# A change to a kernel

A Trainium2 kernel in Tile. Each change is traced through the code before it is run; then its result is given, and at the end why.

## The inputs

From the reference program:

~~~python
D_MODEL = 1024
BATCH = 1
SEQ = 512
DEPTH = 2
CHUNK = 64
N_BRANCH = 4
BRANCH_WIDTH = D_MODEL // N_BRANCH
RET_HEADS = 4
RET_DV = BRANCH_WIDTH // RET_HEADS
RET_DK = RET_DV // 2
ATT_HEADS = 4
ATT_DH = BRANCH_WIDTH // ATT_HEADS
ATT_LEFT_CHUNKS = 8
ATT_MAX_REL = 128
GLA_HEADS = 4
GLA_DV = BRANCH_WIDTH // GLA_HEADS
GLA_DK = GLA_DV // 2
GLA_GATE_RANK = 16
GLA_GATE_TAU = 16.0
S5_GROUP = 16
S5_GROUPS = BRANCH_WIDTH // S5_GROUP
S5_STATE = 64
D_FF = ((8 * D_MODEL // 3 + 255) // 256) * 256
DEEPNORM_ALPHA = (2.0 * DEPTH) ** 0.25
DEEPNORM_BETA = (8.0 * DEPTH) ** -0.25
LN_EPS = 1e-5
IN_SIZES = (
    RET_HEADS * RET_DK, RET_HEADS * RET_DK, RET_HEADS * RET_DV, RET_HEADS * RET_DV,
    ATT_HEADS * ATT_DH, ATT_HEADS * ATT_DH, ATT_HEADS * ATT_DH,
    GLA_HEADS * GLA_DK, GLA_HEADS * GLA_DK, GLA_HEADS * GLA_DV, GLA_HEADS * GLA_DV,
    GLA_GATE_RANK,
    BRANCH_WIDTH,
)
IN_WIDTH = sum(IN_SIZES)
~~~

The reference program's inputs, by name, type and shape:

~~~text
x: float32 [1, 512, 1024]
w_in: float32 [2, 1024, 2576]
gla_w_a: float32 [2, 16, 128]
gla_b_a: float32 [2, 128]
att_rel_bias: float32 [2, 4, 257]
s5_lambda_re: float32 [2, 16, 64]
s5_lambda_im: float32 [2, 16, 64]
s5_log_dt: float32 [2, 16]
s5_b_re: float32 [2, 16, 64, 16]
s5_b_im: float32 [2, 16, 64, 16]
s5_c_re: float32 [2, 16, 16, 64]
s5_c_im: float32 [2, 16, 16, 64]
s5_d: float32 [2, 256]
s5_w_glu: float32 [2, 256, 256]
s5_b_glu: float32 [2, 256]
w_gate: float32 [2, 4, 1024, 1024]
b_gate: float32 [2, 4, 1024]
w_branch: float32 [2, 4, 256, 1024]
w_out: float32 [2, 1024, 1024]
ln1_g: float32 [2, 1024]
ln1_b: float32 [2, 1024]
w_ffn_gate: float32 [2, 1024, 2816]
w_ffn_up: float32 [2, 1024, 2816]
w_ffn_down: float32 [2, 2816, 1024]
ln2_g: float32 [2, 1024]
ln2_b: float32 [2, 1024]
~~~

## The kernel

This version passes the check below.

~~~python
import math
from contextlib import ExitStack
import numpy as np
import concourse.bass as bass
import concourse.tile as tile
from concourse import mybir
from concourse._compat import with_exitstack
F32 = mybir.dt.float32
F32R = mybir.dt.float32r
AF = mybir.ActivationFunctionType
ALU = mybir.AluOpType
AX = mybir.AxisListType
P = 128
S = 512
D = 1024
L = 2
NB = 4
CH = 64
NF = 22
DFF = NF * P
ALPHA = (2.0 * L) ** 0.25
EPS = 1e-5
TWO_PI = 2.0 * math.pi
MAGIC = 12582912.0
C_ID, C_PERM, C_M, C_MASK, C_IND, C_HALF = 0, 128, 256, 384, 640, 642
C_N = 644
S_BG, S_D, S_BGLU, S_LR, S_LI, S_LDT, S_FAR = 0, 32, 34, 36, 44, 52, 60
S_LN = 64
S_N = 96
BUFS = {"a": 49, "sg": 6, "acc": 8}
PARAM = dict(LAG=2, AHEAD=4, N1=6, N2=9, N3=9, G1=4, G2=8, G3=8, G4=8)
def bc(ap, shape):
    return ap.broadcast_to(shape)
@with_exitstack
def trunk_kernel(ctx: ExitStack, tc: tile.TileContext, xn, xt, wt, w2, wbr, wo, wgu, wdn,
                 cst, rot, dtab, par, nbias, wa, sb, sc, wglu, lng, lnb, out):
    LAG, AHEAD, N1, N2, N3, G1, G2, G3, G4 = (
        PARAM[k] for k in ("LAG", "AHEAD", "N1", "N2", "N3", "G1", "G2", "G3", "G4"))
    nc = tc.nc
    V, G, A, T, SP = nc.vector, nc.gpsimd, nc.scalar, nc.tensor, nc.sync
    def pool(name, bufs, **kw):
        return ctx.enter_context(tc.tile_pool(name=name, bufs=bufs, **kw))
    cp = pool("cp", 1)
    wp = pool("wp", 3)
    sm = pool("sm", 2)
    ap_ = pool("ap", 49)
    psm = pool("psm", 3, space=bass.MemoryType.PSUM)
    psx = pool("psx", 5, space=bass.MemoryType.PSUM)
    dr = pool("dr", 1, space=bass.MemoryType.DRAM)
    uid = [0]
    def nm(s):
        uid[0] += 1
        return f"{s}{uid[0]}"
    def slot(s, dt=F32, tag="a"):
        n = nm(s)
        return ap_.tile([P, 512], dt, tag=tag, name=n, bufs=BUFS[tag])
    def mm_ps(s):
        n = nm(s)
        return psm.tile([P, 512], F32, tag="mm", name=n)
    def mx_ps(s):
        n = nm(s)
        return psx.tile([P, 512], F32, tag="mx", name=n)
    def split(h, l, src):
        A.copy(h, src)
        V.tensor_tensor(l, src, h.bitcast(F32), ALU.subtract)
    def split_slots(s, src, tags=("a", "a")):
        h, l = slot(s + "h", F32R, tags[0]), slot(s + "l", F32R, tags[1])
        split(h, l, src)
        return h, l
    def three(pairs):
        (ah, al), (bh, bl) = pairs
        return ((ah, bh), (ah, bl), (al, bh))
    XH = cp.tile([P, 8, S], F32R, name="XH")
    XL = cp.tile([P, 8, S], F32R, name="XL")
    def load_x(k):
        r = slot("xr")
        SP.dma_start(r, xt[:, k, :])
        split(XH[:, k, :], XL[:, k, :], r)
    ct = cp.tile([P, C_N], F32, name="ct")
    pt = cp.tile([P, L, S_N], F32, name="pt")
    ident = ct[:, C_ID:C_ID + P]
    perm = ct[:, C_PERM:C_PERM + P]
    mlat = ct[:, C_M:C_M + P]
    mask = ct[:, C_MASK:C_MASK + 256]
    ind = ct[:, C_IND:C_IND + 2]
    mhalf = ct[:, C_HALF:C_HALF + 1]
    hb = cp.tile([P, L, 36], F32, name="hb")
    NJ = 8 * L
    mag = cp.tile([P, NJ], F32, name="mag")
    cfr = cp.tile([P, NJ], F32, name="cfr")
    cfi = cp.tile([P, NJ], F32, name="cfi")
    EAr = cp.tile([P, NJ, 16], F32, name="EAr")
    EAi = cp.tile([P, NJ, 16], F32, name="EAi")
    EBr = cp.tile([P, NJ, 32], F32, name="EBr")
    EBi = cp.tile([P, NJ, 32], F32, name="EBi")
    def s5_constants():
        SP.dma_start(ct, cst)
        SP.dma_start(pt, par)
        G.tensor_scalar(hb, pt[:, :, 0:36], 0.5, None, ALU.mult)
        def tt(o, a, b, op):
            V.tensor_tensor(o, a, b, op)
        def t16(s):
            n = nm(s)
            return cp.tile([P, NJ], F32, name=n)
        lr, li, dt = t16("lr"), t16("li"), t16("dt")
        for l in range(L):
            o = slice(8 * l, 8 * l + 8)
            V.tensor_copy(lr[:, o], pt[:, l, S_LR:S_LR + 8])
            V.tensor_copy(li[:, o], pt[:, l, S_LI:S_LI + 8])
            A.activation(dt[:, o], pt[:, l, S_LDT:S_LDT + 8], AF.Exp)
        ld, th = t16("ld"), t16("th")
        tt(ld, lr, dt, ALU.mult)
        tt(th, li, dt, ALU.mult)
        A.activation(mag, ld, AF.Exp)
        n9 = 9 * NJ
        w = [slot("s5w") for _ in range(3)]
        thk, kf, kh, sn, t1, pr, pi = (w[i // 3][:, n9 * (i % 3):n9 * (i % 3) + n9] for i in range(7))
        for k in range(9):
            V.tensor_scalar(thk[:, NJ * k:NJ * k + NJ], th, float(2 ** k), None, ALU.mult)
        V.tensor_scalar(kf, thk, 1.0 / TWO_PI, None, ALU.mult)
        V.tensor_scalar(kf, kf, MAGIC, None, ALU.add)
        V.tensor_scalar(kf, kf, -MAGIC, None, ALU.add)
        V.tensor_scalar(kh, kf, MAGIC * 4096.0, None, ALU.add)
        V.tensor_scalar(kh, kh, -MAGIC * 4096.0, None, ALU.add)
        tt(kf, kf, kh, ALU.subtract)
        c1 = 6.28125
        c2 = float(np.float32(np.round((TWO_PI - c1) * 2 ** 21) / 2 ** 21))
        c3 = float(np.float32(TWO_PI - c1 - c2))
        for c in (c1, c2, c3):
            for kk in (kh, kf):
                V.scalar_tensor_tensor(thk, kk, -c, thk, ALU.mult, ALU.add)
        V.tensor_scalar(thk, thk, 3.1415925, -3.1415925, ALU.min, ALU.max)
        A.activation(pi, thk, AF.Sin)
        A.activation(sn, thk, AF.Sin, scale=0.5)
        tt(t1, sn, sn, ALU.mult)
        V.tensor_scalar(pr, t1, -2.0, 1.0, ALU.mult, ALU.add)
        nr, ni, den = t16("nr"), t16("ni"), t16("den")
        a1 = t1[:, 0:NJ]
        tt(nr, mag, pr[:, 0:NJ], ALU.mult)
        V.tensor_scalar(nr, nr, -1.0, None, ALU.add)
        tt(ni, mag, pi[:, 0:NJ], ALU.mult)
        tt(den, lr, lr, ALU.mult)
        tt(a1, li, li, ALU.mult)
        tt(den, den, a1, ALU.add)
        V.reciprocal(den, den)
        tt(cfr, nr, lr, ALU.mult)
        tt(a1, ni, li, ALU.mult)
        tt(cfr, cfr, a1, ALU.add)
        tt(cfr, cfr, den, ALU.mult)
        tt(cfi, ni, lr, ALU.mult)
        tt(a1, nr, li, ALU.mult)
        tt(cfi, cfi, a1, ALU.subtract)
        tt(cfi, cfi, den, ALU.mult)
        u = slot("s5u")
        for (er, ei, k0, lv) in ((EBr, EBi, 0, 5), (EAr, EAi, 5, 4)):
            G.memset(er[:, :, 0:1], 1.0)
            G.memset(ei[:, :, 0:1], 0.0)
            for k in range(lv):
                n = 2 ** k
                sh = [P, NJ, n]
                c = bc(pr[:, NJ * (k0 + k):NJ * (k0 + k + 1)].unsqueeze(2), sh)
                s = bc(pi[:, NJ * (k0 + k):NJ * (k0 + k + 1)].unsqueeze(2), sh)
                uu = u[:, 0:NJ * n].rearrange("p (j n) -> p j n", n=n)
                G.tensor_tensor(uu, ei[:, :, 0:n], s, ALU.mult)
                G.tensor_tensor(er[:, :, n:2 * n], er[:, :, 0:n], c, ALU.mult)
                G.tensor_tensor(er[:, :, n:2 * n], er[:, :, n:2 * n], uu, ALU.subtract)
                G.tensor_tensor(uu, ei[:, :, 0:n], c, ALU.mult)
                G.tensor_tensor(ei[:, :, n:2 * n], er[:, :, 0:n], s, ALU.mult)
                G.tensor_tensor(ei[:, :, n:2 * n], ei[:, :, n:2 * n], uu, ALU.add)
    esp = dr.tile([NJ, 2, P, 512], F32, name="esp")
    def s5_table(jj):
        v3 = lambda a: a.rearrange("p (a b) -> p a b", b=32)
        s3 = [P, 16, 32]
        er, ei, tm, tn = slot("er"), slot("ei"), slot("et"), slot("et")
        ar, ai = (bc(x[:, jj, :].unsqueeze(2), s3) for x in (EAr, EAi))
        br_, bi_ = (bc(x[:, jj:jj + 1, :], s3) for x in (EBr, EBi))
        G.tensor_tensor(v3(er), ar, br_, ALU.mult)
        G.tensor_tensor(v3(tm), ai, bi_, ALU.mult)
        G.tensor_tensor(er, er, tm, ALU.subtract)
        SP.dma_start(esp[jj, 0], er)
        G.tensor_tensor(v3(ei), ar, bi_, ALU.mult)
        G.tensor_tensor(v3(tn), ai, br_, ALU.mult)
        G.tensor_tensor(ei, ei, tn, ALU.add)
        SP.dma_start(esp[jj, 1], ei)
    def wload(src, n=1024):
        r = wp.tile([P, 1024], F32, tag="wr", name=nm("wr"))
        SP.dma_start(r[:, :n], src)
        h = wp.tile([P, 1024], F32R, tag="wh", name=nm("wh"))
        l = wp.tile([P, 1024], F32R, tag="wl", name=nm("wl"))
        with tc.high_priority():
            split(h[:, :n], l[:, :n], r[:, :n])
        return h, l
    def gemm_t(src, s, late=None):
        return gemm_ts([src], s, late)[0]
    def gemm_ts(srcs, s, late=None):
        wl = [wload(x) for x in srcs]
        pss = [mm_ps(s) for _ in srcs]
        for (t0, t1) in (((0, 384), (384, S)) if late else ((0, S),)):
            if t0:
                late()
            for (h, l), ps in zip(wl, pss):
                n = 0
                for w, xx in ((h, XH), (h, XL), (l, XH)):
                    for k in range(8):
                        T.matmul(ps[:, t0:t1], w[:, P * k:P * k + P], xx[:, k, t0:t1],
                                 start=(n == 0), stop=(n == 23))
                        n += 1
        return pss
    def gemm_n(srcs, width, pre=None, late=None):
        pss = [mm_ps("gn") for _ in range(3)] + [mx_ps("gn")]
        ws = []
        def prod(c, t):
            h, l = ws[c]
            for kk in range(2):
                k = 2 * c + kk
                for j, (xx, w) in enumerate(((XH, h), (XL, h), (XH, l))):
                    T.matmul(pss[t][:, :width], xx[:, k, P * t:P * t + P],
                             w[:, kk * width:(kk + 1) * width],
                             start=(k == 0 and j == 0), stop=(k == 7 and j == 2))
        for c in range(4):
            if pre:
                pre(2 * c)
                pre(2 * c + 1)
            ws.append(wload(srcs[c], 2 * width))
            for t in range(3 if late and c < 3 else 4):
                prod(c, t)
            if late and c == 2:
                late()
                for c_ in range(3):
                    prod(c_, 3)
        return pss
    def layer_norm(l, w_, xh, pss, gt, bt, t, last):
        st = sm.tile([P, 2, 6], F32, tag="st", name=nm("st"))
        mv = sm.tile([P, 2], F32, tag="mv", name=nm("mv"))
        ve = sm.tile([P, 1], F32, tag="ve", name=nm("ve"))
        rs = sm.tile([P, 1], F32, tag="rs", name=nm("rs"))
        for h in range(2):
            V.scalar_tensor_tensor(xh[h], xh[h], ALPHA, pss[h], ALU.mult, ALU.add)
            V.bn_stats(st[:, h, :], xh[h])
        V.bn_aggr(mv, st)
        V.tensor_scalar(ve, mv[:, 1:2], EPS, None, ALU.add)
        G.tensor_tensor(rs, ve, mhalf, ALU.pow)
        for h in range(2):
            o = slice(512 * h, 512 * h + 512)
            V.tensor_scalar(xh[h], xh[h], mv[:, 0:1], rs, ALU.subtract, ALU.mult)
            if last:
                V.tensor_tensor(xh[h], xh[h], gt[h], ALU.mult)
                V.tensor_tensor(xh[h], xh[h], bt[h], ALU.add)
                SP.dma_start(out[P * t:P * t + P, o], xh[h])
        def rest():
            tp = [mx_ps("tp") for _ in range(2)]
            xf = [slot("xf") for _ in range(2)]
            for h in range(2):
                for k in range(4):
                    cols = slice(P * k, P * k + P)
                    T.transpose(tp[h][:, cols], xh[h][:, cols], ident)
            for h in range(2):
                for k in range(4):
                    cols = slice(P * k, P * k + P)
                    o = S_LN + 16 * w_ + 4 * h + k
                    g, b = pt[:, l, o:o + 1], pt[:, l, o + 8:o + 9]
                    if h:
                        V.tensor_scalar(xf[h][:, cols], tp[h][:, cols], g, b, ALU.mult, ALU.add)
                    else:
                        A.activation(xf[h][:, cols], tp[h][:, cols], AF.Identity, bias=b, scale=g)
            for h in range(2):
                split(XH[:, 4 * h:4 * h + 4, P * t:P * t + P], XL[:, 4 * h:4 * h + 4, P * t:P * t + P],
                      xf[h].rearrange("p (k c) -> p k c", c=P))
                G.tensor_tensor(xh[h], xh[h], gt[h], ALU.mult)
                G.tensor_tensor(xh[h], xh[h], bt[h], ALU.add)
        return rest
    def proj_ln(l, w_, lh, ll, nk, wsrc, kl, xh, gt, bt, last):
        pss = [[(mm_ps if 2 * t + h < 3 else mx_ps)("pj") for h in range(2)] for t in range(4)]
        ws = {}
        def prod(k, t, halves=(0, 1)):
            h_, l_ = ws[k]
            for j, (a, w) in enumerate(((lh[k], h_), (ll[k], h_), (lh[k], l_))):
                for h in halves:
                    T.matmul(pss[t][h], a[:, P * t:P * t + P], w[:, 512 * h:512 * h + 512],
                             start=(k == 0 and j == 0), stop=(k == nk - 1 and j == 2))
        for k in range(nk - kl):
            ws[k] = wload(wsrc[k])
            for t in range(4):
                prod(k, t)
        for k in range(nk - kl, nk):
            ws[k] = wload(wsrc[k])
        rest = None
        for t in range(4):
            for h in range(2):
                for k in range(nk - kl, nk):
                    prod(k, t, (h,))
            if rest and not last:
                rest()
            rest = layer_norm(l, w_, xh[t], pss[t], gt, bt, t, last)
        return rest
    def ln_params(l, which):
        r = []
        for s, src in (("lg", lng), ("lb", lnb)):
            r.append([slot(s), slot(s)])
            for h in range(2):
                SP.dma_start(r[-1][h], bc(src[l, which][None, 512 * h:512 * h + 512], [P, 512]))
        return r
    def silu_of(ps):
        t, s = slot("st"), slot("sg")
        A.activation(t, ps, AF.Tanh, scale=0.5)
        V.scalar_tensor_tensor(s, t, 1.0, ps, ALU.add, ALU.mult)
        return s
    def head_norm(src, o):
        src3, o3, sh = (x.rearrange("p (a e) -> p a e", e=64) if x is not None else [P, 8, 64]
                        for x in (src, o, None))
        m = sm.tile([P, 8], F32, tag="hm", name=nm("hm"))
        v = sm.tile([P, 8], F32, tag="hv", name=nm("hv"))
        r = sm.tile([P, 8], F32, tag="hr", name=nm("hr"))
        q = slot("hq")
        V.tensor_reduce(m, src3, axis=AX.X, op=ALU.add)
        V.scalar_tensor_tensor(o3, bc(m.unsqueeze(2), sh), -1.0 / 64, src3, ALU.mult, ALU.add)
        A.activation(q, o, AF.Square)
        V.tensor_reduce(v, q.rearrange("p (a e) -> p a e", e=64), axis=AX.X, op=ALU.add)
        V.tensor_scalar(v, v, 1.0 / 64, EPS, ALU.mult, ALU.add)
        G.tensor_tensor(r, v, bc(mhalf, [P, 8]), ALU.pow)
        V.tensor_tensor(o3, o3, bc(r.unsqueeze(2), sh), ALU.mult)
        yield
    def attention(l, q, k, v, br):
        far = pt[:, l, S_FAR:S_FAR + 4]
        nbs, brs_, pr = [], [], {}
        for p in range(2):
            nb = slot("nb")
            nbs.append(nb.rearrange("p (e c) -> p e c", e=2))
            SP.dma_start(nbs[p], nbias[l, :, 2 * p:2 * p + 2, :])
            brs_.append((slot("brh", F32R), slot("brl", F32R)))
        yield
        def scores(h, t):
            p, e = h // 2, h % 2
            rw = slice(64 * e, 64 * e + 64)
            w = P * (t + 1)
            ps = mx_ps("as")
            for j, (a, b) in enumerate(three((q[p], k[p]))):
                T.matmul(ps[:, :w], a[rw, P * t:P * t + P], b[rw, 0:w],
                         start=(j == 0), stop=(j == 2))
            x = slot("pp")
            lo = max(0, P * (t - 1))
            V.scalar_tensor_tensor(x[:, lo:w], ps[:, lo:w], 0.125,
                                   nbs[p][:, e, 256 - (w - lo):256], ALU.mult, ALU.add)
            if lo:
                A.activation(x[:, :lo], ps[:, :lo], AF.Identity, bias=far[:, h:h + 1], scale=0.125)
            m = sm.tile([P, 1], F32, tag="am", name=nm("am"), bufs=4)
            s = sm.tile([P, 1], F32, tag="as", name=nm("as"), bufs=4)
            V.tensor_reduce(m, x[:, :w], axis=AX.X, op=ALU.max, negate=True)
            A.activation(x[:, :w], x[:, :w], AF.Exp, bias=m, accum_out=s)
            V.reciprocal(s, s)
            V.tensor_scalar(x[:, :w], x[:, :w], s, None, ALU.mult)
            pr[h, t] = x
        def transposed(h, s_):
            w = S - P * s_
            ps = mx_ps("at")
            for t in range(s_, 4):
                T.transpose(ps[:, P * (t - s_):P * (t - s_) + P],
                            pr[h, t][:, P * s_:P * s_ + P], ident)
            h_, l_ = slot("pth", F32R), slot("ptl", F32R)
            split(h_[:, :w], l_[:, :w], ps[:, :w])
            return h_[:, :w], l_[:, :w]
        for t in range(4):
            scores(0, t)
            yield
        for h in range(4):
            p, e = h // 2, h % 2
            rw = slice(64 * e, 64 * e + 64)
            po, prev = mx_ps("ao"), None
            for s_ in range(5):
                cur = transposed(h, s_) if s_ < 4 else None
                if s_ < 4:
                    yield
                    if h < 3:
                        scores(h + 1, s_)
                        yield
                if prev:
                    for j, (a, b) in enumerate(three((v[s_ - 1], prev))):
                        T.matmul(po[:, P * (s_ - 1):S], a[:, P * p:P * p + P], b,
                                 start=(s_ == 1 and j == 0), stop=(s_ == 4 and j == 2))
                    yield
                prev = cur
            split(brs_[p][0][rw, :], brs_[p][1][rw, :], po[rw, :])
            br[p] = brs_[p]
            yield
    def rotary(ps, ctab, stab):
        f = slot("rf")
        A.copy(f, ps)
        sw = mx_ps("rs")
        T.matmul(sw, perm, f, start=True, stop=True)
        a, b = slot("ra"), slot("rb")
        V.tensor_tensor(b, sw, stab, ALU.mult)
        V.tensor_tensor(a, f, ctab, ALU.mult)
        V.tensor_tensor(a, a, b, ALU.add)
        return split_slots("rq", a)
    def spread(hl, order):
        x = dr.tile([3, P, 512], F32, name=nm("spr"))
        for i in range(3):
            SP.dma_start(x[i], hl[order[i]].bitcast(F32))
        return x
    def stack(x, r0):
        r, y = slot("skr"), slot("stk", F32R)
        SP.dma_start(r[0:96, :], x[:, r0:r0 + 32, :])
        A.copy(y[0:96, :], r[0:96, :])
        return y
    def retention(q, k, v, gate2, br):
        dt = slot("dt")
        SP.dma_start(dt, dtab)
        qs, ks = {}, {}
        for h in range(4):
            qs[h], ks[h] = stack(q, 32 * h), stack(k, 32 * h)
        yield
        def scores(h, s_):
            w = S - P * s_
            ps = mx_ps("rs")
            T.matmul(ps[:, :w], ks[h][0:96, P * s_:P * s_ + P], qs[h][0:96, P * s_:S],
                     start=True, stop=True)
            f = slot("rsf")
            V.tensor_tensor(f[:, 0:P], ps[:, 0:P], dt[:, P * h:P * h + P], ALU.mult)
            sh, sl = slot("rsh", F32R), slot("rsl", F32R)
            split(sh[:, 0:P], sl[:, 0:P], f[:, 0:P])
            if s_ < 3:
                split(sh[:, P:w], sl[:, P:w], ps[:, P:w])
            st[h, s_] = sh[:, :w], sl[:, :w]
        st, todo = {}, [(h, s_) for h in range(4) for s_ in range(4)]
        for _ in range(2):
            scores(*todo.pop(0))
            yield
        for p in range(2):
            ot = slot("ot")
            for e in range(2):
                h = 2 * p + e
                po = mx_ps("ro")
                for s_ in range(4):
                    if todo:
                        scores(*todo.pop(0))
                        yield
                    for j, (a, b) in enumerate(three((v[s_], st.pop((h, s_))))):
                        T.matmul(po[:, P * s_:S], a[:, P * p:P * p + P], b,
                                 start=(s_ == 0 and j == 0), stop=(s_ == 3 and j == 2))
                    yield
                A.copy(ot[64 * e:64 * e + 64, :], po[64 * e:64 * e + 64, :])
                yield
            ps = mx_ps("rn")
            for t in range(4):
                T.transpose(ps[:, P * t:P * t + P], ot[:, P * t:P * t + P], ident)
            o = slot("ro")
            yield from head_norm(ps, o)
            ps = mx_ps("hn")
            for t in range(4):
                T.transpose(ps[:, P * t:P * t + P], o[:, P * t:P * t + P], ident)
            f = slot("hf")
            V.scalar_tensor_tensor(f, ps, 0.5, gate2[p], ALU.mult, ALU.mult)
            br[p] = split_slots("br", f)
            yield
    def gla_in(pss):
        gk, gv = slot("gk"), []
        ga = sm.tile([P, 4, 32], F32, tag="ga", name=nm("ga"))
        G.memset(ga[:, :, 16:32], 1.0)
        for t in range(4):
            A.copy(gk[:, P * t:P * t + P], pss[t][:, 0:P])
            A.copy(ga[:, t, 0:16], pss[t][:, 384:400])
            g = slot("gv", F32R)
            split(g[:, 0:256], g[:, 256:512], pss[t][:, 128:384])
            gv.append(g)
        return gk, ga, gv
    def gla(l, gk, ga, gv, qf, gate2, br):
        wa_t = slot("wa")
        SP.dma_start(wa_t[0:32, 0:P], wa[l])
        yield
        ps = mx_ps("ga")
        for t in range(4):
            T.transpose(ps[0:32, P * t:P * t + P], ga[:, t, :], ident)
        gat = slot("gat")
        A.copy(gat[0:32, :], ps[0:32, :])
        q = []
        for e in range(2):
            h, l_ = slot("qh", F32R), slot("ql", F32R)
            v4 = [a.rearrange("p (t e c) -> p t e c", e=2, c=64) for a in (h, l_, qf)]
            G.memset(v4[0][:, :, 1 - e, :].bitcast(F32), 0.0)
            G.memset(v4[1][:, :, 1 - e, :].bitcast(F32), 0.0)
            split(v4[0][:, :, e, :], v4[1][:, :, e, :], v4[2][:, :, e, :])
            q.append((h, l_))
        yield
        z = mx_ps("gz")
        for t in range(4):
            T.matmul(z[:, P * t:P * t + P], gat[0:32, P * t:P * t + P], wa_t[0:32, 0:P],
                     start=True, stop=True)
        e, la = slot("ge"), slot("la")
        A.activation(e, z, AF.Abs)
        A.activation(e, e, AF.Exp, scale=-1.0)
        A.activation(e, e, AF.Ln, bias=1.0)
        V.scalar_tensor_tensor(la, z, 0.0, e, ALU.min, ALU.subtract)
        yield
        ps = mx_ps("gs")
        T.matmul(ps, mlat, la, start=True, stop=True)
        A.activation(e, ps, AF.Exp)
        V.tensor_tensor(e, e, gk, ALU.mult)
        ps = mx_ps("gl")
        for t in range(4):
            T.matmul(ps[:, 2 * t:2 * t + 2], la[:, P * t:P * t + P], ind, start=True, stop=True)
        gc = sm.tile([P, 8], F32, tag="gc", name=nm("gc"))
        A.activation(gc, ps[:, 0:8], AF.Exp)
        kdh = split_slots("kd", e)
        yield
        o, po, prev, sts = [], None, None, {}
        for t in range(5):
            if t < 4:
                s = slot("gs")
                for e_ in range(2):
                    c = 2 * t + e_
                    rw = slice(64 * e_, 64 * e_ + 64)
                    ps = mx_ps("gu")
                    for j, (a, b0) in enumerate(((kdh[0], 0), (kdh[0], 256), (kdh[1], 0))):
                        T.matmul(ps[:, 0:256], a[rw, P * t:P * t + P], gv[t][rw, b0:b0 + 256],
                                 start=(j == 0), stop=(j == 2))
                    cur = s[:, 256 * e_:256 * e_ + 256]
                    V.tensor_tensor(cur, ps[:, 0:256], mask, ALU.mult)
                    if prev is not None:
                        V.scalar_tensor_tensor(cur, prev, gc[:, c:c + 1], cur, ALU.mult, ALU.add)
                    prev = cur
                sts[t] = split_slots("gs", s)
                yield
            if t > 0:
                u = t - 1
                if u % 2 == 0:
                    po = mx_ps("go")
                n = 0
                for e_ in range(2):
                    cols = slice(256 * e_, 256 * e_ + 256)
                    for a, b in three((q[e_], sts[u])):
                        T.matmul(po[:, 256 * (u % 2):256 * (u % 2) + 256], a[:, P * u:P * u + P],
                                 b[:, cols], start=(n == 0), stop=(n == 5))
                        n += 1
                yield
                if u % 2:
                    f = slot("go")
                    yield from head_norm(po, f)
                    o.append(f)
        for p in range(2):
            ps = mx_ps("hn")
            for t in range(4):
                c = 256 * (t % 2) + P * p
                T.transpose(ps[:, P * t:P * t + P], o[t // 2][:, c:c + P], ident)
            f = slot("hf")
            V.scalar_tensor_tensor(f, ps, 0.5, gate2[p], ALU.mult, ALU.mult)
            br[p] = split_slots("br", f)
            yield
    def s5(l, us, uspr, br):
        bst = []
        for c in range(4):
            r, b = slot("sbr"), slot("sbs", F32R)
            SP.dma_start(r[0:96, :], sb[l, :, 512 * c:512 * c + 512])
            A.copy(b[0:96, :], r[0:96, :])
            V.tensor_tensor(b[64:96, :], r[64:96, :], b[64:96, :].bitcast(F32), ALU.subtract)
            bst.append(b)
        c_f, cc, t_ = slot("scf"), slot("scc"), slot("sct")
        SP.dma_start(c_f, sc[l])
        sh3 = [P, 8, 32]
        cv = lambda a, i: a.rearrange("p (i j c) -> p i j c", i=2, c=32)[:, i]
        fr = bc(cfr[:, 8 * l:8 * l + 8].unsqueeze(2), sh3)
        fi = bc(cfi[:, 8 * l:8 * l + 8].unsqueeze(2), sh3)
        G.tensor_tensor(cv(cc, 0), cv(c_f, 0), fr, ALU.mult)
        G.tensor_tensor(cv(t_, 0), cv(c_f, 1), fi, ALU.mult)
        G.tensor_tensor(cv(cc, 0), cv(cc, 0), cv(t_, 0), ALU.subtract)
        G.tensor_tensor(cv(cc, 1), cv(c_f, 0), fi, ALU.mult)
        G.tensor_tensor(cv(t_, 1), cv(c_f, 1), fr, ALU.mult)
        V.scalar_tensor_tensor(cv(cc, 1), cv(cc, 1), -1.0, cv(t_, 1), ALU.mult, ALU.subtract)
        yield
        yg, tabs, xs, py, ust = [], {}, {}, {}, {}
        def load_table(j):
            ust[j] = stack(uspr[j // 4], 32 * (j % 4))
            tabs[j] = (slot("er"), slot("ei"))
            for x in range(2):
                SP.dma_start(tabs[j][x], esp[8 * l + j, x])
        def inputs(j):
            u0, g0 = 32 * (j % 4), j // 4
            cpd = slot("cpd", F32R)
            G.memset(cpd.bitcast(F32), 0.0)
            cp4 = cpd.rearrange("p (s i c) -> p s i c", s=2, i=2)
            csrc = cc.rearrange("p (i j c) -> p i j c", i=2, c=32)[:, :, j]
            split(cp4[:, 0, :, u0:u0 + 32], cp4[:, 1, :, u0:u0 + 32], csrc)
            vv = []
            u = ust.pop(j)
            for i in range(2):
                ps = mx_ps("sv")
                c0 = 256 * (j % 2) + P * i
                T.matmul(ps, bst[j // 2][0:96, c0:c0 + P], u[0:96, :], start=True, stop=True)
                vv.append(ps)
            er, ei = tabs[j]
            m1, m2, m3, m4 = (slot("sm") for _ in range(4))
            V.tensor_tensor(m1, vv[0], er, ALU.mult)
            V.tensor_tensor(m4, vv[0], ei, ALU.mult)
            V.tensor_tensor(m2, vv[1], ei, ALU.mult)
            V.tensor_tensor(m3, vv[1], er, ALU.mult)
            V.tensor_tensor(m1, m1, m2, ALU.add)
            V.tensor_tensor(m3, m3, m4, ALU.subtract)
            return cp4, m1, m2, m3, m4
        def states(j, cp4, m1, m2, m3, m4):
            er, ei = tabs.pop(j)
            mg = bc(mag[:, 8 * l + j:8 * l + j + 1], [P, 512])
            V.tensor_tensor_scan(m2, mg, m1, 0.0, ALU.mult, ALU.add)
            V.tensor_tensor_scan(m4, mg, m3, 0.0, ALU.mult, ALU.add)
            V.tensor_tensor(m1, er, m2, ALU.mult)
            V.tensor_tensor(m3, ei, m4, ALU.mult)
            V.tensor_tensor(m1, m1, m3, ALU.subtract)
            V.tensor_tensor(m3, er, m4, ALU.mult)
            V.tensor_tensor(er, ei, m2, ALU.mult)
            V.tensor_tensor(m3, m3, er, ALU.add)
            xs[j] = cp4, split_slots("xr", m1), split_slots("xi", m3)
        def outputs(j):
            g0 = j // 4
            if j % 4 == 0:
                py[g0] = mx_ps("sy")
            cp4, xr, xi = xs.pop(j)
            for i, xx in enumerate((xr, xi)):
                for n, (a, b) in enumerate(three(((0, 1), xx))):
                    T.matmul(py[g0], cp4[:, a, i, :], b, start=(j % 4 == 0 and i == 0 and n == 0),
                             stop=(j % 4 == 3 and i == 1 and n == 2))
            if j % 4 == 3:
                y, q, th = slot("sy"), slot("sq"), slot("sth")
                d = pt[:, l, S_D + g0:S_D + g0 + 1]
                for u, z in ((us[g0][1], py[g0]), (us[g0][0], y)):
                    V.scalar_tensor_tensor(y, u.bitcast(F32), d, z, ALU.mult, ALU.add)
                A.activation(q, y, AF.Square)
                V.tensor_scalar(q, q, 0.044715, 1.0, ALU.mult, ALU.add)
                V.tensor_tensor(q, q, y, ALU.mult)
                A.activation(th, q, AF.Tanh, scale=math.sqrt(2.0 / math.pi))
                V.scalar_tensor_tensor(y, th, 1.0, y, ALU.add, ALU.mult)
                yg.append((y, split_slots("yg", y)))
        load_table(0)
        for j in range(8 + LAG):
            if j < 7:
                load_table(j + 1)
            if j < 8:
                m = inputs(j)
                yield
                states(j, *m)
                yield
            if j >= LAG:
                outputs(j - LAG)
                yield
            if j == 7:
                wg = slot("swg")
                SP.dma_start(wg, wglu[l])
            if j == 8:
                wgh = split_slots("swg", wg)
        for p in range(2):
            ps = mx_ps("sg")
            n = 0
            for k in range(2):
                for a, b in three((wgh, yg[k][1])):
                    c0 = 256 * k + P * p
                    T.matmul(ps, a[:, c0:c0 + P], b, start=(n == 0), stop=(n == 5))
                    n += 1
            th, f = slot("sth"), slot("sf")
            A.activation(th, ps, AF.Tanh, bias=hb[:, l, S_BGLU + p:S_BGLU + p + 1], scale=0.25)
            V.scalar_tensor_tensor(th, th, 1.0, yg[p][0], ALU.add, ALU.mult)
            V.tensor_scalar(f, th, 0.25, None, ALU.mult)
            br[p] = split_slots("br", f)
            yield
    def gate_stream(l, order, brs, mix):
        sgs, bws, acc = {}, {}, [None] * 8
        def gate(bi, i):
            pg = gemm_t(wt[l, 13 + 8 * bi + i], "pg")
            sgs[bi, i] = slot("sg", tag="sg")
            A.activation(sgs[bi, i], pg, AF.Tanh, bias=hb[:, l, 8 * bi + i:8 * bi + i + 1], scale=0.5)
        def load(bi, c):
            bws[bi, c] = slot("bwr")
            SP.dma_start(bws[bi, c], wbr[l, bi, c])
        def branch(bi, i, first, last):
            sg = sgs.pop((bi, i))
            pb = mm_ps("pb")
            n = 0
            for k in range(2):
                for a, b in three((bws[bi, i // 2], brs[bi][k])):
                    c0 = 256 * (i % 2) + P * k
                    T.matmul(pb, a[:, c0:c0 + P], b, start=(n == 0), stop=(n == 5))
                    n += 1
            if first:
                acc[i] = slot("acc", tag="acc")
                V.scalar_tensor_tensor(acc[i], sg, 1.0, pb, ALU.add, ALU.mult)
            else:
                V.scalar_tensor_tensor(sg, sg, 1.0, pb, ALU.add, ALU.mult)
                G.tensor_tensor(acc[i], acc[i], sg, ALU.add)
            if last:
                h, l_ = slot("mh", F32R), slot("ml", F32R)
                A.activation(h, acc[i], AF.Copy, scale=0.5)
                V.scalar_tensor_tensor(l_, acc[i], 0.5, h.bitcast(F32), ALU.mult, ALU.subtract)
                mix.append((h, l_))
        todo = [(bi, i) for bi in order for i in range(8)]
        for k in range(len(todo) + AHEAD):
            if k < len(todo):
                gate(*todo[k])
            j = k - AHEAD + 3
            if 0 <= j < len(todo) and j % 2 == 0:
                load(todo[j][0], todo[j][1] // 2)
            j = k - AHEAD + 1
            if 0 <= j < len(todo) and j % 2 == 0:
                c = (todo[j][0], todo[j][1] // 2)
                bws[c] = split_slots("bw", bws[c])
            if k >= AHEAD:
                branch(*todo[k - AHEAD], k - AHEAD < 8, k - AHEAD >= 24)
            yield
    def run(*gens):
        lists = [[g, n, 0, True] for g, n in gens]
        k = 0
        while any(x[3] for x in lists):
            live = [x for x in lists if x[3]]
            x = min(live, key=lambda y: (y[2] + 1) / y[1])
            x[2] += 1
            try:
                next(x[0])
            except StopIteration:
                x[3] = False
            k += 1
    def chain(*gens):
        for g in gens:
            yield from g
    xsp = dr.tile([S, D], F32, name="xsp")
    rest = None
    for l in range(L):
        tt_ = lambda i, s: gemm_t(wt[l, i], s)
        pv = gemm_n(w2[l, 0], 512, load_x if l == 0 else None, rest)
        if l > 0:
            for t in range(4):
                for h in range(2):
                    SP.dma_start(xsp[P * t:P * t + P, 512 * h:512 * h + 512], xh[t][h])
        vr, va = [], []
        for t in range(4):
            for c, v in enumerate((vr, va)):
                x = slot("v", F32R)
                split(x[:, 0:256], x[:, 256:512], pv[t][:, 256 * c:256 * c + 256])
                v.append((x[:, 0:256], x[:, 256:512]))
        su, uspr = [], []
        for i in range(2):
            ps = tt_(11 + i, "su")
            su.append(split_slots("u", ps))
            uspr.append(spread(su[i], (0, 1, 0)))
        if l == 0:
            s5_constants()
        aq = [split_slots("aq", tt_(4 + i, "aq")) for i in range(2)]
        ak = [split_slots("ak", tt_(6 + i, "ak")) for i in range(2)]
        brs = [[None, None] for _ in range(4)]
        mix = []
        rd = {}
        def ret_proj():
            tabs = []
            for i in range(4):
                tabs.append(slot("rot"))
                SP.dma_start(tabs[i], rot[i])
            rd["q"] = spread(rotary(tt_(0, "rq"), *tabs[0:2]), (0, 1, 0))
            yield
            rd["k"] = spread(rotary(tt_(1, "rk"), *tabs[2:4]), (0, 0, 1))
            yield
            rd["g"] = []
            for i in range(2):
                rd["g"].append(silu_of(tt_(2 + i, "rg")))
                yield
        def gla_proj():
            rd["kv"] = gla_in(gemm_n(w2[l, 1], 400))
            yield
            rd["gq"] = slot("gq")
            A.activation(rd["gq"], tt_(8, "gq"), AF.Copy, scale=32.0 ** -0.5)
            yield
            rd["gg"] = []
            for i in range(2):
                rd["gg"].append(silu_of(tt_(9 + i, "gr")))
                yield
        g_s5 = s5(l, su, uspr, brs[3])
        g_gate = gate_stream(l, (1, 0, 2, 3), brs, mix)
        def tables():
            for j in range(8):
                s5_table(j)
                yield
        if l == 0:
            run((tables(), 8))
        run((attention(l, aq, ak, va, brs[1]), 54), (ret_proj(), 4), (_take(g_gate, G1), G1),
            (_take(g_s5, N1), N1))
        run((retention(rd["q"], rd["k"], vr, rd["g"], brs[0]), 43), (_take(g_gate, G2), G2),
            (gla_proj(), 4), (_take(g_s5, N2), N2))
        run((gla(l, *rd["kv"], rd["gq"], rd["gg"], brs[2]), 18), (_take(g_gate, G3), G3),
            (_take(g_s5, N3), N3))
        run((g_s5, 30 - N1 - N2 - N3), (_take(g_gate, G4), G4))
        xh = [[slot("x") for _ in range(2)] for _ in range(4)]
        for t in range(4):
            for h in range(2):
                src = xn if l == 0 else xsp
                SP.dma_start(xh[t][h], src[P * t:P * t + P, 512 * h:512 * h + 512])
        gt, bt = ln_params(l, 0)
        run((g_gate, 8))
        rest = proj_ln(l, 0, [m[0] for m in mix], [m[1] for m in mix], 8, wo[l], 3, xh, gt, bt, False)
        gt, bt = ln_params(l, 1)
        ghs, gls = [], []
        for f in range(NF):
            pg, pu = gemm_ts([wgu[l, 2 * f], wgu[l, 2 * f + 1]], "pg", rest if f == 0 else None)
            s = slot("fs")
            A.activation(s, pg, AF.Silu)
            V.tensor_tensor(s, s, pu, ALU.mult)
            h, l_ = split_slots("g", s, ("acc", "acc") if f < 4 else ("sg", "sg") if f < 7 else ("a", "a"))
            ghs.append(h)
            gls.append(l_)
            if l + 1 < L and f % 2 == 1 and f < 16:
                s5_table(8 * l + 8 + f // 2)
        rest = proj_ln(l, 1, ghs, gls, NF, wdn[l], 3, xh, gt, bt, l == L - 1)
def _take(g, n):
    for _ in range(n):
        try:
            next(g)
        except StopIteration:
            return
        yield
def _tiles(w):
    *b, k, n = w.shape
    w = w.reshape(*b, k // P, P, n // P, P)
    nb = len(b)
    w = np.moveaxis(w, nb + 2, nb)
    w = np.swapaxes(w, nb + 1, nb + 2)
    return np.ascontiguousarray(w.reshape(*b, n // P, P, k))
def _constants():
    f = np.float32
    c = np.zeros((P, C_N), f)
    i = np.arange(P)
    c[:, C_ID:C_ID + P] = np.eye(P, dtype=f)
    d = i % 32
    swap = i - d + (d + 16) % 32
    c[swap, C_PERM + i] = 1.0
    later = (i[:, None] > i[None, :]) & (i[:, None] // CH == i[None, :] // CH)
    c[:, C_M:C_M + P] = later * f(1.0 / 16)
    c[:, C_MASK:C_MASK + 256] = (i[:, None] // 32 == np.arange(256)[None, :] // 64)
    for e in range(2):
        c[:, C_IND + e] = (i // CH == e) * f(1.0 / 16)
    c[:, C_HALF] = -0.5
    inv = f(1.0) / (f(10000.0) ** (np.arange(16, dtype=f) / f(16)))
    ang = np.arange(S, dtype=f)[:, None] * inv[None, :]
    cos, sin = np.cos(ang).T, np.sin(ang).T
    g = np.repeat(1.0 - 2.0 ** (-5.0 - np.arange(4, dtype=np.float64)), 32)[:, None]
    cos = np.tile(np.concatenate([cos, cos]), (4, 1)).astype(np.float64)
    sin = np.tile(np.concatenate([-sin, sin]), (4, 1)).astype(np.float64)
    n = np.arange(S)[None, :]
    rot = np.stack([cos * g ** n, sin * g ** n, cos * g ** -n * 32.0 ** -0.5, sin * g ** -n * 32.0 ** -0.5])
    m, n = np.arange(P)[:, None], np.arange(P)[None, :]
    dtab = [np.where(n < m, h ** (2.0 * (m - n)), 1.0) * (m // CH <= n // CH) for h in g[::32, 0]]
    dtab = np.concatenate(dtab, axis=1)
    return c, rot.astype(f), dtab.astype(f)
def _layout(inp):
    f = np.float32
    a = {k: np.asarray(v) for k, v in inp.items()}
    w = a["w_in"]
    cut = np.cumsum([0, 128, 128, 256, 256, 256, 256, 256, 128, 128, 256, 256, 16, 256])
    rq, rk, rv, rg, aq, ak, av, gq, gk, gv, gr, ga, su = (
        w[:, :, cut[i]:cut[i + 1]] for i in range(13))
    r = {}
    x = a["x"].reshape(S, D)
    r["xn"] = np.ascontiguousarray(x)
    r["xt"] = np.ascontiguousarray(x.T.reshape(8, P, S).transpose(1, 0, 2))
    t_in = _tiles(np.concatenate([rq, rk, rg, aq, ak, gq, gr, su], axis=2))
    gates = _tiles(a["w_gate"]).reshape(L, NB * 8, P, D)
    r["wt"] = np.concatenate([t_in, gates], axis=1)
    two = []
    for cols in ((rv, av), (gk, gv, ga)):
        c = np.concatenate(cols, axis=2)
        n = c.shape[2]
        two.append(np.ascontiguousarray(
            c.reshape(L, 4, 2, P, n).transpose(0, 1, 3, 2, 4).reshape(L, 4, P, 2 * n)))
    r["w2a"], r["w2b"] = two
    wb = _tiles(a["w_branch"])
    r["wbr"] = np.ascontiguousarray(
        wb.reshape(L, NB, 4, 2, P, 256).transpose(0, 1, 2, 4, 3, 5).reshape(L, NB, 4, P, 512))
    r["wo"] = a["w_out"].reshape(L, 8, P, D)
    r["wgu"] = np.stack([_tiles(a["w_ffn_gate"]), _tiles(a["w_ffn_up"])], axis=2).reshape(L, 2 * NF, P, D)
    r["wdn"] = a["w_ffn_down"].reshape(L, NF, P, D)
    r["cst"], r["rot"], r["dtab"] = _constants()
    par = np.zeros((P, L, S_N), f)
    par[:, :, S_BG:S_BG + 32] = a["b_gate"].reshape(L, 32, P).transpose(2, 0, 1)
    par[:, :, S_D:S_D + 2] = a["s5_d"].reshape(L, 2, P).transpose(2, 0, 1)
    par[:, :, S_BGLU:S_BGLU + 2] = a["s5_b_glu"].reshape(L, 2, P).transpose(2, 0, 1)
    par[:, :, S_LR:S_LR + 8] = a["s5_lambda_re"].reshape(L, 8, P).transpose(2, 0, 1)
    par[:, :, S_LI:S_LI + 8] = a["s5_lambda_im"].reshape(L, 8, P).transpose(2, 0, 1)
    par[:, :, S_LDT:S_LDT + 8] = np.repeat(a["s5_log_dt"], 64, axis=1).reshape(L, 8, P).transpose(2, 0, 1)
    par[:, :, S_FAR:S_FAR + 4] = a["att_rel_bias"][:, :, 256][None]
    for w in range(2):
        for i, n in enumerate((f"ln{w + 1}_g", f"ln{w + 1}_b")):
            o = S_LN + 16 * w + 8 * i
            par[:, :, o:o + 8] = a[n].reshape(L, 8, P).transpose(2, 0, 1)
    r["par"] = par
    q, kk = np.arange(P)[:, None], np.arange(256)[None, :]
    rel = np.clip(q - (kk - P), -128, 128) + 128
    nb = a["att_rel_bias"][:, :, rel]
    nb[:, :, np.broadcast_to((q < CH) & (kk >= P + CH), (P, 256))] = f(-1e30)
    r["nbias"] = np.ascontiguousarray(nb.transpose(0, 2, 1, 3))
    wa = np.zeros((L, 32, P), f)
    wa[:, :16] = a["gla_w_a"]
    wa[:, 16] = a["gla_b_a"]
    r["wa"] = wa
    sb = np.zeros((L, 3, 2, 16, 8, 2, 2, 64), f)
    sc = np.zeros((L, 2, 64, 2, 8, 2, 16), f)
    for i, (b, c) in enumerate((("s5_b_re", "s5_c_re"), ("s5_b_im", "s5_c_im"))):
        bb = a[b].reshape(L, 8, 2, 64, 16)
        c_ = a[c].reshape(L, 8, 2, 16, 64)
        for e in range(2):
            sb[:, :, e, :, :, i, e, :] = bb[:, :, e].transpose(0, 3, 1, 2)[:, None]
            sc[:, e, :, i, :, e, :] = c_[:, :, e].transpose(0, 3, 1, 2)
    r["sb"] = sb.reshape(L, 96, 2048)
    r["sc"] = sc.reshape(L, P, 512)
    r["wglu"] = np.ascontiguousarray(
        a["s5_w_glu"].reshape(L, 2, P, 256).transpose(0, 2, 1, 3).reshape(L, P, 512))
    r["lng"] = np.stack([a["ln1_g"], a["ln2_g"]], axis=1)
    r["lnb"] = np.stack([a["ln1_b"], a["ln2_b"]], axis=1)
    return r
def _emit(tc, t):
    a = dict(t)
    l2 = [[t["w2a"][l], t["w2b"][l]] for l in range(L)]
    class _W2:
        def __getitem__(self, i):
            return l2[i[0]][i[1]]
    a.pop("w2a")
    a.pop("w2b")
    trunk_kernel(tc, w2=_W2(), **a)
def kernel(**inputs):
    import concourse.bacc as _bacc
    from concourse.bass_utils import run_bass_kernel_spmd as _run
    nc = _bacc.Bacc("TRN2", target_bir_lowering=False, num_devices=1)
    arrays, args = {}, {}
    for name, v in _layout(inputs).items():
        arrays["in_" + name] = v
        args[name] = nc.dram_tensor("in_" + name, v.shape, mybir.dt.from_np(v.dtype),
                                    kind="ExternalInput").ap()
    args["out"] = nc.dram_tensor("out_0_dram", (S, D), F32, kind="ExternalOutput").ap()
    with tile.TileContext(nc) as tc:
        _emit(tc, args)
    r = _run(nc, [arrays], core_ids=[0])
    return r.results[0]["out_0_dram"].reshape(1, S, D)
~~~

## The check

Each version is built for the chip and then run in the instruction-level simulator with its race detector on. The run must end, and the outputs must be finite and agree with the reference within bounds. A version can fail by a data race, a semaphore race, a deadlock, NaN or inf, wrong values, a read of memory that it has not written, or a refusal by the build. The simulator fills memory that was never written with NaN and refuses most reads of bytes that still belong to an earlier tile. Tile gives a tile its slot at its first write; tiles of one tag take their slots in the order in which the code first writes them, while other ready work may be reordered; a deadlock over slots is found when the kernel is built.

## Change 1, to the kernel above

~~~diff
--- before.py
+++ after.py
@@ -772,9 +772,9 @@
             for j in range(8):
                 s5_table(j)
                 yield
-        if l == 0:
-            run((tables(), 8))
-        run((attention(l, aq, ak, va, brs[1]), 54), (ret_proj(), 4), (_take(g_gate, G1), G1),
+        next(g_s5)
+        tab = [(tables(), 8)] if l == 0 else []
+        run(*tab, (attention(l, aq, ak, va, brs[1]), 54), (ret_proj(), 4), (_take(g_gate, G1), G1),
             (_take(g_s5, N1), N1))
         run((retention(rd["q"], rd["k"], vr, rd["g"], brs[0]), 43), (_take(g_gate, G2), G2),
             (gla_proj(), 4), (_take(g_s5, N2), N2))
~~~

### Trace

1. The diff, in order.
 - `if l == 0: run((tables(), 8))` is removed. It wrote all of `esp[0..7]` before the branches were traced.
 - `next(g_s5)` advances the `s5` generator to its first `yield`: `bst`, `c_f`, `cc` and `t_`, tag "a".
 - `tab` puts `tables()` with weight 8 at the head of the first `run`, for l=0 only. Its slots are `er`, `ei` and two `et`; its target is DRAM tile `esp`.
 - Attention, ret_proj, gate and s5 keep their weights 54, 4, 4 and 6.

2. `next(g_s5)`: are its sources ready? It loads `sb` and `sc`, which are inputs, and reads `cfr` and `cfi`. `s5_constants()` is traced at l=0 before `g_s5` exists and writes both. Nothing up to the first `yield` touches `esp`. This hunk is harmless in its data.

3. What does the next resume of `s5` do? After that `yield` come `load_table(0)`, then at j=0 `if j < 7: load_table(j + 1)`, so `load_table(1)`, then `m = inputs(0)` and a `yield`. `load_table` issues `SP.dma_start(tabs[j][x], esp[8 * l + j, x])`. The first s5 turn inside `run` therefore reads both `esp[0]` and `esp[1]`. In the old code that turn was spent on the `bst` part.

4. The order in `run`: `min(live, key=lambda y: (y[2] + 1) / y[1])`, where a tie goes to the earlier list entry.
 - Attention turns 1 to 6 have keys 1/54 to 6/54 = 0.111.
 - Tables turn 1 has key 1/8 = 0.125: `s5_table(0)` writes `esp[0, 0]` and `esp[0, 1]`.
 - Attention turns 7, 8 and 9 have keys up to 9/54 = 0.1667, the last tied with s5 but listed earlier.
 - s5 turn 1 has key 1/6 = 0.1667: it reads `esp[0]` and `esp[1]`.
 - Tables turn 2 has key 2/8 = 0.25: `s5_table(1)` writes `esp[1]`.
 In traced order the read of `esp[1]` comes before its only write.

5. Does anything close this? Tile takes its dependencies from the traced order. For `esp[1]` it sees a read followed by a write, so it makes the write wait for the read, which fixes the wrong order. No other line writes `esp[1]`: the calls in the feed-forward loop use `8 * l + 8 + f // 2`, which is 8 to 15. The bytes are therefore unwritten at the read on every schedule.

6. Later trips. s5 turn 2 (0.333) is `states(0)`. Turn 3 (0.5) reads `esp[2]`; tables turns 3 (0.375) and 4 (0.5, earlier in the list) are done by then. Turn 5 (0.833) reads `esp[3]`, written at 0.5. N2 and N3 fall after all eight tables. Only `esp[1]` is early. At l=1 `tab` is empty, and `esp[8..15]` were written during layer 0's feed-forward, so that layer is in order.

7. Where do the bytes go? `tabs[1]` feeds `inputs(1)`: `V.tensor_tensor(m1, vv[0], er, ALU.mult)`. The scan in `states(1)` carries the values on, and `outputs(1)` accumulates into `py[0]`, which reaches `yg` and the S5 branch. Memory never written holds NaN, so the effect also reaches the output if the read itself is not stopped.

8. Slots of tag "a", 49 in all: could the interleaving close a cycle at the build? Near 0.25 about 20 are held by v, u, aq and ak, 5 by `bst` and `cc`, 2 by `nb`, 4 by `pr`, 2 by pth/ptl, and 10 by s5 turn 1 (four table tiles, `u`, `cpd`, four `sm`): 43. A table trip adds at most 4, giving 47. `ret_proj` then adds 4 rot tiles, `rf` and `rb`, giving 49, and `ra` can take the slot of the sine table once `rb` has been formed. This is tight but no cycle is shown. The count rests on the traced order, so some risk of a deadlock remains.

9. Engine and memory legality: the instructions and operands are unchanged, only moved. GpSimd still multiplies SBUF tiles, and DMA still moves DRAM to SBUF.

10. Weighing: the read of `esp[1]` before `s5_table(1)` is certain on every schedule, because the traced order decides it. NaN downstream is its consequence, and a slot deadlock is only possible. The forecast is a failure by a read of never-written DRAM.

Verdict before the run: it reads memory that it has not written, or goes out of bounds (chance of passing: 3 in 100).

### Result

The version produced NaN or inf.

~~~text
NonfiniteError: esp_87 has 65536 nan elements, 100%
~~~

## Trying a fix

Steps 3 to 5 found it. The 65536 NaN elements are 128 × 512, one plane of `esp`, likely `esp[1, 0]`, unwritten when the first s5 turn reads it. Both table turns must precede key 1/6; a larger weight for `tables()` supplies that while keeping the interleaving.

~~~diff
--- before.py
+++ after.py
@@ -774,5 +774,5 @@
                 yield
         next(g_s5)
-        tab = [(tables(), 8)] if l == 0 else []
+        tab = [(tables(), 16)] if l == 0 else []
         run(*tab, (attention(l, aq, ak, va, brs[1]), 54), (ret_proj(), 4), (_take(g_gate, G1), G1),
             (_take(g_s5, N1), N1))
~~~

Table turn 2 now has key 2/16 = 0.125, before the s5 turn at 1/6; all eight tables are traced by key 0.5, where a tie favours them, so every read follows its write. The remaining risk is tag "a": the early s5 turns bring attention near 48 of 49 slots, which the first fault may have hidden. Earlier tables meet fewer live tiles, so passing is likely. Chance of passing: 77 in 100.

The patched version passed the check.

The pass confirms that the raised weight puts each table's write before its read, a cure that keeps both parts of the change; this version was not run on a chip. It gives up spreading `tables()` beyond key 0.5. "Both table turns must precede key 1/6" is too strict: weight 12 ties, and `tables()` is listed first. "Earlier tables meet fewer live tiles" fails for `s5_table(2)`: about 43 at 0.1875 against 40 at 0.375. "Which the first fault may have hidden" is wrong as well: a deadlock over slots is found at the build, before any table is read, so the NaN could not hide one.

## Why change 1 failed

The deciding rule comes from the code and the stated checker: dependencies follow traced order, so Tile can only make the later write wait for the read, and unwritten memory holds NaN. In the passing kernel the same load was protected by `run((tables(), 8))`, which finished all eight tables first.

A chip would be harmed too: the enforced order delivers whatever bytes lay in that DRAM instead of the table (not run).

The trace in hindsight. The cause was reached. Steps 3 and 4 decided it, and the patched version, which changes only the weight of `tables()`, bears them out. Step 7 had foreseen the NaN; it was caught at `esp` itself, before the S5 branch.

Recounted: 9/54 ties with 1/6 and attention stands earlier; step 8's 43 is 20 + 5 + 2 + 4 + 2 + 10, and its 49 holds with the four table slots already released.

The failing version got past the build, so step 8's slot deadlock did not occur there, nor in the patched version. No step rested on left-out lines.

To carry over. When a change interleaves a producer generator with its consumer or advances one by `next`, compute the scheduler keys of their turns and check that every slice that passes between them, prefetched ones included, is written in traced order before it is read.
